# A change to a kernel

A Trainium2 kernel in raw Bass. Each change is traced through the code before it is run; then its result is given, and at the end why.

## The inputs

From the reference program:

~~~python
D_MODEL = 1024
BATCH = 1
SEQ = 1024
DEPTH = 1
CHUNK = 64
PLE_DIM = 256
EPS = 1e-6
LRU_WIDTH = D_MODEL // 2
LRU_BLOCKS = 8
LRU_BLOCK = LRU_WIDTH // LRU_BLOCKS
CONV_WIDTH = 4
LRU_C = 8.0
N_Q_HEADS = 8
N_KV_HEADS = 2
HEAD_DIM = 64
Q_GROUP = N_Q_HEADS // N_KV_HEADS
WINDOW = 128
WINDOW_CHUNKS = WINDOW // CHUNK
ATTN_WIDTH = N_Q_HEADS * HEAD_DIM
KV_WIDTH = N_KV_HEADS * HEAD_DIM
MIX_WIDTH = LRU_WIDTH + ATTN_WIDTH
IN_WIDTH = 2 * LRU_WIDTH + ATTN_WIDTH + 2 * KV_WIDTH
D_FF = 4 * D_MODEL
NEG_INF = -1e30
kernel_name = "hymba_rglru_swa_sink_alibi_block"
_drawn_inputs = setup_inputs
def setup_inputs(seed: int = 0) -> dict:
    key = jax.random.key(seed)
    ks = jax.random.split(key, 24)
    f32 = jnp.float32
    def nrm(k, shape, scale):
        return jax.random.normal(k, shape, f32) * scale
    def gain(k, shape):
        return 1.0 + 0.05 * jax.random.normal(k, shape, f32)
    a0 = jax.random.uniform(ks[10], (DEPTH, LRU_WIDTH), f32, 0.9, 0.999)
    base = a0 ** (1.0 / LRU_C)
    lam = jnp.log(base) - jnp.log1p(-base)
    return {
        "x": nrm(ks[0], (BATCH, SEQ, D_MODEL), 1.0),
        "p": nrm(ks[1], (DEPTH, BATCH, SEQ, PLE_DIM), 1.0),
        "g_mix": gain(ks[2], (DEPTH, D_MODEL)),
        "w_in": nrm(ks[3], (DEPTH, D_MODEL, IN_WIDTH), D_MODEL ** -0.5),
        "w_conv": nrm(ks[4], (DEPTH, CONV_WIDTH, LRU_WIDTH), CONV_WIDTH ** -0.5),
        "b_conv": nrm(ks[5], (DEPTH, LRU_WIDTH), 0.02),
        "w_lru_a": nrm(ks[6], (DEPTH, LRU_BLOCKS, LRU_BLOCK, LRU_BLOCK), LRU_BLOCK ** -0.5),
        "b_lru_a": nrm(ks[7], (DEPTH, LRU_WIDTH), 0.02),
        "w_lru_i": nrm(ks[8], (DEPTH, LRU_BLOCKS, LRU_BLOCK, LRU_BLOCK), LRU_BLOCK ** -0.5),
        "b_lru_i": nrm(ks[9], (DEPTH, LRU_WIDTH), 0.02),
        "lru_lambda": lam,
        "sinks": nrm(ks[11], (DEPTH, N_Q_HEADS), 0.5),
        "g_lru_out": gain(ks[12], (DEPTH, LRU_WIDTH)),
        "g_attn_out": gain(ks[13], (DEPTH, ATTN_WIDTH)),
        "w_out": nrm(ks[14], (DEPTH, MIX_WIDTH, D_MODEL), MIX_WIDTH ** -0.5),
        "g_ffn": gain(ks[15], (DEPTH, D_MODEL)),
        "w_ff1": nrm(ks[16], (DEPTH, D_MODEL, D_FF), D_MODEL ** -0.5),
        "w_ff2": nrm(ks[17], (DEPTH, D_FF, D_MODEL), D_FF ** -0.5),
        "g_ple": gain(ks[18], (DEPTH, D_MODEL)),
        "w_ple_gate": nrm(ks[19], (DEPTH, D_MODEL, D_MODEL), D_MODEL ** -0.5),
        "w_ple_proj": nrm(ks[20], (DEPTH, PLE_DIM, D_MODEL), PLE_DIM ** -0.5),
        "g_final": gain(ks[21], (D_MODEL,)),
    }
def setup_inputs(seed=0):
    import zlib
    import numpy as np
    out = dict(_drawn_inputs(seed))
    spreads = {}
    factors = {'b_lru_a': 21.369, 'b_lru_i': 8.0, 'g_ple': 25.929}
    for name, (base, spread) in spreads.items():
        noise = np.random.default_rng([zlib.crc32(name.encode()), seed]).standard_normal(out[name].shape)
        drawn = base * np.exp(spread * noise) if base else spread * noise
        out[name] = __import__('jax').numpy.asarray(drawn.astype(out[name].dtype))
    for name, factor in factors.items():
        out[name] = (out[name] * factor).astype(out[name].dtype)
    return out
~~~

## The kernel

This version passes the check below. Parts that the changes do not touch are left out, as marked.

~~~python
from contextlib import ExitStack
import numpy as np
import concourse.bass as bass
from concourse import mybir
F32 = mybir.dt.float32
F32R = mybir.dt.float32r
ALU = mybir.AluOpType
ACT = mybir.ActivationFunctionType
AX = mybir.AxisListType
P = 128
SEQ = 1024
D = 1024
KD = D // P
HALF = SEQ // 2
LRU = D // 2
LT = LRU // P
ATT = D // 2
HD = 64
NQ, NKV = 8, 2
CHUNK = 64
KVW = NKV * HD
IN_W = 2 * LRU + ATT + 2 * KVW
FF = 4 * D
PLE = 256
EPS = 1e-6
NEG_INF = -1e30
UNITS = SEQ // (2 * CHUNK)
PAD = CHUNK
PIECE = 2048
HP = PIECE // 2
QP = HP // 2
STAGES = 4
IN_PIECES = IN_W // 256
OUT_PIECES = 4
FF_BLOCK = 256
FF_BLOCKS = FF // FF_BLOCK
GATE_PIECES = D // 256
PARTS = ((0, HALF), (HALF, HALF // 2), (HALF + HALF // 2, HALF // 2))
LAST = len(PARTS) - 1
FF_FIRST = IN_PIECES + OUT_PIECES
GATE_FIRST = FF_FIRST + 2 * FF_BLOCKS
IN_GROUPS = 4 * IN_PIECES
L_GROUPS = 16
A_GROUPS = 16
L0 = IN_GROUPS
A0 = L0 + L_GROUPS
MAIN_GROUPS = A0 + A_GROUPS
IN_BANKS = 4
OUT_BANKS = 3
A_BANKS = (1, 2, 0, 3)
GATE_AT = [5, 9, 13, 17]
H_MIX, H_LRU, H_ATT, H_FFN, H_PLE = 0, 16, 24, 32, 48
SS_MIX, SS_LRU, SS_ATT, SS_FFN, SS_PLE, SS_FIN = 0, 2, 4, 6, 8, 10
SQ_TILES = [8, 8, 4, 4, 4, 4, 8, 8, 8, 8] + [KD] * len(PARTS)
SQ_BY = [sum(SQ_TILES[:n + 1]) for n in range(len(SQ_TILES))]
RING = 2
POOL_OUT, DVE_OUT = (6, 7), (0, 1, 2, 3, 4, 5)
OUT_AT = {14: ((0, 0), (1, 0)), 15: ((2, 0), (3, 0)), 16: ((4, 0),), 17: ((5, 0),), 18: ((6, 0),), 19: ((7, 0),),
          21: ((0, 1), (1, 1)), 22: ((2, 1), (3, 1), (4, 1)), 23: ((5, 1), (6, 1), (7, 1))}
LAST_STORES = (slice(0, 1), slice(1, 3), slice(6, 8), slice(3, 5), slice(5, 6))
RING_FREE = 2
VEC = {}
for _name, _n in (("g_mix", KD), ("w_conv", 4 * LT), ("b_conv", LT), ("b_lru_a", LT), ("b_lru_i", LT),
                  ("lru_lambda", LT), ("g_lru_out", LT), ("g_attn_out", LT), ("g_ffn", KD), ("g_ple", KD),
                  ("g_final", KD), ("sinks", 8)):
    VEC[_name] = slice(sum(v.stop - v.start for v in VEC.values()), sum(v.stop - v.start for v in VEC.values()) + _n)
NVEC = sum(v.stop - v.start for v in VEC.values())
def build(nc, x, p, vectors, gates_w, w_in, w_out, w_ff1, w_ff2, w_ple_gate, w_ple_proj, alibi, out):
    ctx = ExitStack()
    with ctx:
        KB = 1024
        base = -(-(nc.sbuf_base) // 32) * 32
        def at(name, offset, shape, dt=F32):
            return nc.alloc_sbuf_tensor_at(name, shape, dt, offset=base + offset)
        def sem(name):
            return ctx.enter_context(nc.semaphore(name))
        XT, HH, HL, WH, WL, ST = 0, 32 * KB, 64 * KB, 96 * KB, 112 * KB, 128 * KB
        T, Y, G, Q = 144 * KB, 160 * KB, 176 * KB, 192 * KB
        KV = 208 * KB
        xT = at("xT", XT, [P, KD, SEQ])
        h_hi = at("h_hi", HH, [P, KD, SEQ], F32R)
        h_lo = at("h_lo", HL, [P, KD, SEQ], F32R)
        w_hi = at("w_hi", WH, [P, 2, PIECE], F32R)
        w_lo = at("w_lo", WL, [P, 2, PIECE], F32R)
        stage = at("stage", ST, [P, STAGES, HP])
        gate_w = at("gate_w", Q, [P, 2, LT, P])
        sq = at("sq", T, [P, RING, HALF])
        acc = at("acc", T + 4 * KB, [P, SEQ])
        lru_r = at("lru_r", T, [P, SEQ])
        lru_i = at("lru_i", T + 4 * KB, [P, SEQ])
        lru_u = at("lru_u", T + 8 * KB, [P, SEQ])
        lru_x = at("lru_x", T + 12 * KB, [P, SEQ])
        yl = at("yl", Y, [P, LT, SEQ])
        gl = at("gl", G, [P, LT, SEQ])
        r_lru = at("r_lru", G + 4 * KB, [P, SEQ])
        qT = at("qT", Q, [P, SEQ // CHUNK, LT, CHUNK])
        kT = at("kT", KV, [P, PAD + SEQ])
        vT = at("vT", KV + 4 * (PAD + SEQ), [P, PAD + SEQ])
        v_win = at("v_win", T + 8 * KB, [P, SEQ // CHUNK, P])
        prob = at("prob", G, [P, 2, 1024])
        probT = at("probT", G + 8 * KB, [P, 1024])
        bias = at("bias", G + 12 * KB, [P, 512])
        scaled = at("scaled", T + 8 * KB, [P, 2, HALF])
        r_ffn = at("r_ffn", KV, [P, SEQ])
        u_hi = at("u_hi", Y, [P, 2, SEQ], F32R)
        u_lo = at("u_lo", Y + 8 * KB, [P, 2, SEQ], F32R)
        relu = at("relu", G, [P, 2, HALF])
        usq = at("usq", G + 4 * KB, [P, 2, HALF])
        pT = at("pT", G + 8 * KB, [P, 2, SEQ])
        pT_hi = at("pT_hi", T, [P, 2, SEQ], F32R)
        pT_lo = at("pT_lo", T + 8 * KB, [P, 2, SEQ], F32R)
        pw_hi = at("pw_hi", Q, [P, PIECE], F32R)
        pw_lo = at("pw_lo", Q + 8 * KB, [P, PIECE], F32R)
        gt = at("gt", G, [P, 2, HALF])
        r_fin = at("r_fin", KV, [P, SEQ])
        sq2 = at("sq2", G + 4 * KB, [P, RING, HALF])
        acc2 = at("acc2", KV + 4 * (PAD + SEQ), [P, SEQ])
        o_ring = at("o_ring", Y, [P, KD, HALF])
        at_byte = KV + 2 * 4 * (PAD + SEQ)
        small = {}
        for name, shape in (("r_mix", [P, SEQ]), ("ident", [P, P]), ("ones", [P, P]), ("vec", [P, NVEC]),
                            ("nsink", [P, 8]), ("eps", [P, 1]),
                            ("lam", [P, 6, LT]), ("nmax", [P, 2, 8]), ("smax", [P, 2, 8]),
                            ("esink", [P, 2, 8]), ("den", [P, 2, 8])):
            small[name] = at(name, at_byte, shape)
            at_byte += -(-4 * int(np.prod(shape[1:])) // 32) * 32
        r_mix, ident, ones, vec = (small[n] for n in ("r_mix", "ident", "ones", "vec"))
        nsink, eps, lam = (small[n] for n in ("nsink", "eps", "lam"))
        nmax, smax, esink, den = (small[n] for n in ("nmax", "smax", "esink", "den"))
        (v_mix, v_conv, v_bconv, v_ba, v_bi, v_lam, v_lru, v_att, v_ffn, v_ple, v_fin, sink) = (
            vec[:, VEC[n]] for n in VEC)
        c_tanh, c_exp = lam[:, 4, :], lam[:, 5, :]
        bank = [ctx.enter_context(nc.psum_tensor(f"bank{i}", [P, HALF], F32)) for i in range(8)]
        x_in = [sem(f"x_in{i}") for i in range(8)]
        stage_in = [sem(f"stage_in{i}") for i in range(STAGES)]
        vec_in, gatew_in, bias_in, p_in = sem("vec_in"), sem("gatew_in"), sem("bias_in"), sem("p_in")
        first_w_in, first_x_in, last_done = sem("first_w_in"), sem("first_x_in"), sem("last_done")
        first_high, first_low = sem("first_high"), sem("first_low")
        out_ready = [sem(f"out_ready{k}") for k in range(KD)]
        out_done = [sem(f"out_done{pair}") for pair in range(KD // 2)]
        consts, w_split, sq_used, p_ready, pool_chain = (
            sem(n) for n in ("consts", "w_split", "sq_used", "p_ready", "pool_chain"))
        main_done, gates_done, ss_done, vt_done, s_done, pt_done, o_done, ff1_done, ff2_done, gate_done, ple_done = (
            sem(n) for n in ("main_done", "gates_done", "ss_done", "vt_done", "s_done", "pt_done", "o_done",
                             "ff1_done", "ff2_done", "gate_done", "ple_done"))
        w_high, h_high, sq_done, rms_done, lam_exp, gates_sig, lru_tanh, lru_exp, lru_root = (
            sem(n) for n in ("w_high", "h_high", "sq_done", "rms_done", "lam_exp", "gates_sig", "lru_tanh",
                             "lru_exp", "lru_root"))
        gelu_done, vt_read, exp_done, pt0_read, u_high, pp_high, gate_sig, x_scaled = (
            sem(n) for n in ("gelu_done", "vt_read", "exp_done", "pt0_read", "u_high", "pp_high", "gate_sig",
                             "x_scaled"))
        dve_chain, lam_abs, lam_ready, h_ready, main_free, conv_done, lru_m2, state_done = (
            sem(n) for n in ("dve_chain", "lam_abs", "lam_ready", "h_ready", "main_free", "conv_done", "lru_m2",
                             "state_done"))
        y_done, y_normed, s_read, max_done, den_done, pt1_read, o_read, pads_ready = (
            sem(n) for n in ("y_done", "y_normed", "s_read", "max_done", "den_done", "pt1_read", "o_read",
                             "pads_ready"))
        relu_done, u_sq, u_ready, y_added, pp_ready, gate_scaled, x_gated, fin_ready = (
            sem(n) for n in ("relu_done", "u_sq", "u_ready", "y_added", "pp_ready", "gate_scaled", "x_gated",
                             "fin_ready"))
        def half(hf):
            return slice(hf * HALF, (hf + 1) * HALF)
        def ffn_number(k, hf):
            return H_FFN + 8 * (k // 4) + 4 * hf + k % 4
        def q_tile(j, hf):
            return qT[:, hf * 8:(hf + 1) * 8, j, :]
        def by_chunk(ap):
            return ap.rearrange("p (c q) -> p c q", q=CHUNK)
        def slot(n):
            return (n - (n > GATE_FIRST)) % 2
        def main_bank(g):
            if g < L0:
                return bank[g % IN_BANKS], g - IN_BANKS if g >= IN_BANKS else None
            if g < A0:
                i = (g - L0) % OUT_BANKS
                if g - L0 < OUT_BANKS:
                    return bank[i], max(q for q in range(L0) if q % IN_BANKS == i)
                return bank[i], g - OUT_BANKS
            i = A_BANKS[(g - A0) % 4]
            if g - A0 < 4:
                return bank[i], max(q for q in range(L0, A0) if (q - L0) % OUT_BANKS == i) if i < OUT_BANKS else None
            return bank[i], g - 4
        def piece_free(eng, n):
            if n < IN_PIECES:
                eng.wait_ge(main_done, 4 * (n + 1))
            else:
                eng.wait_ge(main_done, IN_GROUPS + 8 * (n - IN_PIECES + 1))
        def tokens(part):
            return slice(PARTS[part][0], sum(PARTS[part]))
        def span(n):
            return (half(n % 2), HALF) if n < SS_FIN else (tokens(n - SS_FIN), PARTS[n - SS_FIN][1])
        def ring_tile(ring, q):
            return ring[:, q % RING, :] if q < SQ_BY[SS_FIN] else ring[:, q % RING, 0:PARTS[LAST][1]]
        def result(k, part):
            first, width = PARTS[part]
            return o_ring[:, k, first % HALF:first % HALF + width]
        def add_square(eng, n, i, ring, total):
            q = SQ_BY[n] - SQ_TILES[n] + i
            if n >= 2 and i == 0:
                eng.wait_ge(ss_done, n - 1)
            eng.wait_ge(sq_done, q + 1)
            if q >= 1:
                eng.wait_ge(sq_used, q)
            dst, src = total[:, span(n)[0]], ring_tile(ring, q)
            if i == 0:
                eng.tensor_copy(dst, src).then_inc(sq_used, 1)
            else:
                eng.tensor_tensor(dst, dst, src, ALU.add).then_inc(sq_used, 1)
        block = ctx.enter_context(nc.Block())
        @block.sync
        def _(sp):
            def load_x(i):
                hf, k = i // 4, 2 * (i % 4)
                sp.dma_start(xT[:, k:k + 2, half(hf)], x.rearrange("(k p) t -> p k t", p=P)[:, k:k + 2, half(hf)]
                             ).then_inc(x_in[i], 16)
            def load_half(s, src):
                if s >= STAGES:
                    sp.wait_ge(w_split, s - STAGES + 1)
                sp.dma_start(stage[:, s % STAGES, :], src).then_inc(stage_in[s % STAGES], 16)
            def load_piece(n, w, i):
                for h in range(2):
                    load_half(2 * n + h, w[i, h])
            sp.dma_start(stage[:, 0, 0:QP], w_in[0, 0, :, 0:QP]).then_inc(first_w_in, 16)
            sp.dma_start(vec[:, :], vectors).then_inc(vec_in, 16)
            sp.dma_start(xT[:, 0, half(0)], x[0:P, half(0)]).then_inc(first_x_in, 16)
            sp.dma_start(stage[:, 0, QP:HP], w_in[0, 0, :, QP:HP]).then_inc(stage_in[0], 16)
            sp.dma_start(xT[:, 1, half(0)], x[P:2 * P, half(0)]).then_inc(x_in[0], 16)
            load_x(1)
            load_half(1, w_in[0, 1])
            load_x(2)
            for i in range(3, 8):
                load_x(i)
            for n in range(1, IN_PIECES):
                load_piece(n, w_in, n)
                if n == 1:
                    sp.dma_start(gate_w[:, :, :, :], gates_w).then_inc(gatew_in, 16)
            load_piece(IN_PIECES, w_out, 0)
            sp.wait_ge(y_done, LT)
            sp.dma_start(bias[:, :], alibi).then_inc(bias_in, 16)
            for i in range(1, OUT_PIECES):
                load_piece(IN_PIECES + i, w_out, i)
            with sp.Fori(0, FF_BLOCKS) as b:
                for i in range(4):
                    s0 = 2 * FF_FIRST + i
                    sp.wait_ge(w_split, 4 * b + (s0 - STAGES + 1))
                    sp.dma_start(stage[:, s0 % STAGES, :], (w_ff1 if i < 2 else w_ff2)[b, i % 2]
                                 ).then_inc(stage_in[s0 % STAGES], 16)
            for i in range(1 + GATE_PIECES * len(PARTS)):
                if i == 1:
                    load_piece(GATE_FIRST + i, w_ple_proj, 0)
                else:
                    load_piece(GATE_FIRST + i, w_ple_gate, (0 if i == 0 else i - 1) % GATE_PIECES)
            out_tiles = out.rearrange("(k p) t -> p k t", p=P)
            for part in range(LAST):
                for pair in range(KD // 2):
                    k = 2 * pair
                    sp.wait_ge(out_ready[k], part + 1)
                    sp.wait_ge(out_ready[k + 1], part + 1)
                    sp.dma_start(out_tiles[:, k:k + 2, tokens(part)], result(slice(k, k + 2), part)
                                 ).then_inc(out_done[pair], 16)
            for run in LAST_STORES:
                for k in range(run.start, run.stop):
                    sp.wait_ge(out_ready[k], LAST + 1)
                sp.dma_start(out_tiles[:, run, tokens(LAST)], result(run, LAST)).then_inc(last_done, 16)
            for pair in range(KD // 2):
                sp.wait_ge(out_done[pair], 16 * LAST)
            sp.wait_ge(last_done, 16 * len(LAST_STORES))
        @block.gpsimd
        def _(pool):
            pool.memset(ident[:, :], 0.0).then_inc(pool_chain, 1)
            pool.memset(ones[:, :], 1.0).then_inc(consts, 1)
            pool.memset(eps[:, :], EPS).then_inc(consts, 1)
            pool.wait_ge(pool_chain, 1)
            pool.affine_select(out=ident[:, :], in_=ident[:, :], compare_op=ALU.not_equal, fill=1.0,
                               base=0, pattern=[[-1, P]], channel_multiplier=1).then_inc(consts, 1)
            def low(s, dst=None):
                n = s // 2
                pool.wait_ge(w_high, s + 1)
                o = (s % 2) * HP
                lo, hi = (w_lo[:, slot(n), o:o + HP], w_hi[:, slot(n), o:o + HP]) if dst is None else dst
                pool.tensor_tensor(lo, stage[:, s % STAGES, :], hi, ALU.subtract).then_inc(w_split, 1)
            def sums(n, ring, total):
                for i in range(SQ_TILES[n]):
                    add_square(pool, n, i, ring, total)
            def probs(u):
                pool.wait_ge(den_done, u + 1)
                e = prob[:, u % 2, :].rearrange("p (b k) -> p b k", k=P)
                pool.tensor_tensor(e, e, den[:, u % 2, :].unsqueeze(2).to_broadcast([P, 8, P]),
                                   ALU.mult).then_inc(p_ready, 1)
            pool.wait_ge(w_split, 1)
            low(1)
            for i in range(2, KD):
                add_square(pool, SS_MIX + 1, i, sq, acc)
            for n in range(2, IN_PIECES):
                low(2 * n)
                low(2 * n + 1)
                if n == 5:
                    sums(SS_LRU, sq, acc)
                    sums(SS_LRU + 1, sq, acc)
            low(2 * 7)
            low(2 * 7 + 1)
            probs(0)
            probs(1)
            low(2 * 8)
            low(2 * 8 + 1)
            for p_ in range(8):
# ... lines 307 to 346 left out
        def _(pe):
            def passes(o, whi, wlo, hh, hl, first, last):
                pe.matmul(o, whi, hh, start=first, stop=False)
                pe.matmul(o, whi, hl, start=False, stop=False)
                return pe.matmul(o, wlo, hh, start=False, stop=last)
# ... lines 352 to 385 left out
            def sum_rows(n, total, b):
                pe.wait_ge(sq_used, SQ_BY[n])
                if n >= 1:
                    pe.wait_ge(rms_done, n)
                tok, width = span(n)
                pe.matmul(bank[b][:, 0:width], ones[:, :], total[:, tok], start=True, stop=True
                          ).then_inc(ss_done, 1)
            def gates(j):
                pe.wait_ge(gatew_in, 16)
                pe.wait_ge(conv_done, j + 1)
                for hf in range(2):
                    for i in range(2):
                        b = 4 + 2 * hf + i
                        if j >= 1:
                            pe.wait_ge(gates_sig, 4 * (j - 1) + 2 * hf + i + 1)
                        else:
                            pe.wait_ge(rms_done, SS_MIX + 2)
                        pe.matmul(bank[b][:, :], gate_w[:, i, j, :], lru_x[:, half(hf)], start=True, stop=True
                                  ).then_inc(gates_done, 1)
            def turn_v(i):
                pe.wait_ge(main_free, 4 * 4 + 4)
                pe.wait_ge(pads_ready, 2)
                if i >= 2:
                    pe.wait_ge(vt_read, i - 1)
                else:
                    pe.wait_ge(gates_sig, 16)
                for c in range(4 * i, 4 * i + 4):
                    last = pe.transpose(bank[6 + i % 2][:, (c % 4) * P:(c % 4 + 1) * P],
                                        vT[:, c * CHUNK:c * CHUNK + P], ident[:, :])
                last.then_inc(vt_done, 1)
            def scores(u):
                pe.wait_ge(main_free, IN_GROUPS - (0 if u >= UNITS // 2 else 2))
                for g in range(NKV):
                    if u >= 1:
                        pe.wait_ge(s_read, 2 * (u - 1) + g + 1)
                    else:
                        pe.wait_ge(rms_done, SS_LRU + 2)
                    r = slice(g * HD, (g + 1) * HD)
                    for cp in range(2):
# ... lines 425 to 430 left out
            def turn_p(u):
                pe.wait_ge(p_ready, u + 1)
                for g in range(NKV):
                    if u >= 1:
                        pe.wait_ge(pt0_read if g == 0 else pt1_read, u)
                    else:
                        pe.wait_ge(vt_read, 4)
                    for i in range(4):
                        last = pe.transpose(bank[6 + g][:, i * P:(i + 1) * P],
                                            prob[:, u % 2, (4 * g + i) * P:(4 * g + i + 1) * P], ident[:, :])
                    last.then_inc(pt_done, 1)
# ... lines 442 to 460 left out
            for g in range(4, IN_GROUPS):
# ... lines 462 to 465 left out
                if g in (22, 23):
                    sum_rows(SS_LRU + g - 22, acc, 5)
                if 21 <= g < 25:
                    turn_v(g - 21)
# ... lines 470 to 494 left out
            def ff1(b, hf, m):
                j = 2 * hf + m
                if j == 0:
                    pe.wait_ge(w_split, 4 * b + 2 * (FF_FIRST + 1))
                pe.wait_ge(relu_done, 4 * b + (j + 1))
                for k in range(KD):
                    c = k * 256 + m * P
                    hh, hl = h_hi[:, k, half(hf)], h_lo[:, k, half(hf)]
                    last = passes(bank[j][:, :], w_hi[:, n1, c:c + P], w_lo[:, n1, c:c + P], hh, hl,
                                  k == 0, k == KD - 1)
                last.then_inc(ff1_done, 1)
# ... lines 506 to 583 left out
        def _(act):
            def high(s, dst=None):
                n = s // 2
                act.wait_ge(stage_in[s % STAGES], stage_count(s))
                o = (s % 2) * HP
                hi = w_hi[:, slot(n), o:o + HP] if dst is None else dst
                act.activation(hi, stage[:, s % STAGES, :], ACT.Copy).then_inc(w_high, 1)
            def stage_count(s):
                return 16 * (s // STAGES + 1)
            def split_high(i, src, scale, k, hf):
                dst = h_hi[:, k, half(hf)]
                if H_ATT <= i < H_FFN:
                    dst = by_chunk(dst)
                if scale is None:
                    act.activation(dst, src, ACT.Copy).then_inc(h_high, 1)
                else:
                    act.activation(dst, src, ACT.Copy, scale=scale).then_inc(h_high, 1)
            def square(q, ring, src):
                if q >= RING:
                    act.wait_ge(sq_used, q - RING + 1)
                dst = ring_tile(ring, q)
                if SQ_BY[SS_LRU + 1] <= q < SQ_BY[SS_ATT + 1]:
                    dst = by_chunk(dst)
                act.activation(dst, src, ACT.Square).then_inc(sq_done, 1)
            def root(n, b, dst, width):
                act.wait_ge(ss_done, n + 1)
                tok, cols = span(n)
                act.activation(dst[:, tok], bank[b][:, 0:cols], ACT.Sqrt, bias=eps[:, 0:1],
                               scale=1.0 / width).then_inc(rms_done, 1)
# ... lines 613 to 625 left out
                        act.wait_ge(stage_in[0], 16)
                        act.activation(w_hi[:, 0, QP:HP], stage[:, 0, QP:HP], ACT.Copy).then_inc(w_high, 1)
                    if hf == 0 and k == 2:
                        high(1)
                    if hf == 1 and k == 3:
                        root(SS_MIX, 7, r_mix, D)
            root(SS_MIX + 1, 7, r_mix, D)
            act.wait_ge(w_high, 4)
            act.wait_ge(lam_abs, 1)
            act.activation(lam[:, 1, :], lam[:, 0, :], ACT.Exp, scale=-1.0).then_inc(lam_exp, 1)
            def lru_gates(j):
                if j >= 1:
                    act.wait_ge(state_done, j)
                for hf in range(2):
                    for i, (dst, bv) in enumerate(((lru_r, v_ba), (lru_i, v_bi))):
                        act.wait_ge(gates_done, 4 * j + 2 * hf + i + 1)
                        act.activation(dst[:, half(hf)], bank[4 + 2 * hf + i][:, :], ACT.Sigmoid,
                                       bias=bv[:, j:j + 1]).then_inc(gates_sig, 1)
                act.wait_ge(lam_ready, 1)
                act.wait_ge(gates_sig, 4 * j + 4)
                act.activation(lru_u[:, :], lru_r[:, :], ACT.Tanh, scale=c_tanh[:, j:j + 1]).then_inc(lru_tanh, 1)
                act.wait_ge(lru_tanh, j + 1)
                act.activation(lru_r[:, :], lru_r[:, :], ACT.Exp, scale=c_exp[:, j:j + 1]).then_inc(lru_exp, 1)
            for g in range(IN_GROUPS):
                P_, r = g // 4, g % 4
                if r == 0 and P_ >= 1:
                    n = P_ + 1
                    piece_free(act, n - 2)
                    high(2 * n)
                    high(2 * n + 1)
                if g in GATE_AT:
                    lru_gates(GATE_AT.index(g))
                if g - 1 in GATE_AT:
                    j = GATE_AT.index(g - 1)
                    act.wait_ge(lru_m2, j + 1)
                    act.activation(lru_u[:, :], lru_u[:, :], ACT.Sqrt).then_inc(lru_root, 1)
                if g in (15, 18):
                    for j in (2 * (g == 18), 2 * (g == 18) + 1):
                        act.wait_ge(main_free, 12 if g == 15 else 16)
                        act.activation(gl[:, j, :], gl[:, j, :], ACT.Gelu_apprx_tanh).then_inc(gelu_done, 1)
                if g in (20, 21):
                    hf = g - 20
                    act.wait_ge(state_done, LT)
                    for j in range(LT):
                        act.wait_ge(y_done, j + 1)
                        square(SQ_BY[SS_LRU + hf] - 4 + j, sq, yl[:, j, half(hf)])
                if g in (22, 23):
                    root(SS_LRU + g - 22, 5, r_lru, LRU)
                if 21 <= g < 25:
                    i = g - 21
                    act.wait_ge(vt_done, i + 1)
                    act.wait_ge(state_done, LT)
                    act.activation(v_win[:, 4 * i:4 * i + 4, :], bank[6 + i % 2][:, :].rearrange(
                        "p (c d) -> p c d", d=P), ACT.Copy).then_inc(vt_read, 1)
            def exps(u):
                act.wait_ge(max_done, u + 1)
                for i in range(8):
                    e = prob[:, u % 2, i * P:(i + 1) * P]
                    act.activation(e, e, ACT.Exp, bias=nmax[:, u % 2, i:i + 1],
                                   accum_out=den[:, u % 2, i:i + 1]).then_inc(exp_done, 1)
                act.activation(esink[:, u % 2, :], smax[:, u % 2, :], ACT.Exp).then_inc(exp_done, 1)
            def lru_high(hf):
                act.wait_ge(main_done, IN_GROUPS - 2 + 2 * hf)
                for j in range(LT):
                    act.wait_ge(y_normed, 4 * hf + j + 1)
                    split_high(H_LRU + 4 * hf + j, yl[:, j, half(hf)], None, j, hf)
            lru_high(0)
            exps(0)
            lru_high(1)
            exps(1)
            piece_free(act, 6)
            high(2 * 8)
            high(2 * 8 + 1)
            for u in range(UNITS):
                act.wait_ge(pt_done, 2 * u + 1)
                if u >= 1:
                    act.wait_ge(o_done, u)
                act.activation(probT[:, 0:512], bank[6][:, :], ACT.Copy).then_inc(pt0_read, 1)
                if u == 4:
                    piece_free(act, 7)
                    high(2 * 9)
                    high(2 * 9 + 1)
                if u + 2 < UNITS:
                    exps(u + 2)
                if u in (5, 6):
                    for j in (2 * (u - 5), 2 * (u - 5) + 1):
                        split_high(H_ATT + j, q_tile(j, 0), v_att[:, j:j + 1], LT + j, 0)
                        square(SQ_BY[SS_ATT] - 4 + j, sq, q_tile(j, 0))
            root(SS_ATT, 4, r_mix, ATT)
            act.wait_ge(o_read, UNITS)
            for j in range(LT):
                split_high(H_ATT + 4 + j, q_tile(j, 1), v_att[:, j:j + 1], LT + j, 1)
            for j in range(LT):
                square(SQ_BY[SS_ATT + 1] - 4 + j, sq, q_tile(j, 1))
            piece_free(act, 8)
            high(2 * 10)
            high(2 * 10 + 1)
            root(SS_ATT + 1, 5, r_mix, ATT)
            act.dma_start(pT[:, :, :], p.rearrange("(k q) t -> q k t", q=P)).then_inc(p_in, 16)
            def ffn_high(k, hf):
                act.wait_ge(main_free, A0 + 8 * (k // 4) + 4 * hf + k % 4 + 1)
                if k == 0:
                    act.wait_ge(main_done, A0)
                if k == 4:
                    act.wait_ge(main_done, MAIN_GROUPS - 4 + 4 * hf)
                split_high(ffn_number(k, hf), xT[:, k, half(hf)], v_ffn[:, k:k + 1], k, hf)
            def ffn_square(k, hf):
                act.wait_ge(main_free, A0 + 8 * (k // 4) + 4 * hf + k % 4 + 1)
                square(SQ_BY[SS_FFN + hf] - 8 + k, sq, xT[:, k, half(hf)])
            for k in range(4):
                ffn_square(k, 0)
                ffn_high(k, 0)
            piece_free(act, 9)
            high(2 * FF_FIRST)
            high(2 * FF_FIRST + 1)
            for k in range(4):
                ffn_high(k, 1)
            for k in range(4, KD):
                ffn_square(k, 0)
                ffn_high(k, 0)
            for k in range(4):
                ffn_square(k, 1)
            root(SS_FFN, 7, r_ffn, D)
            for k in range(4, KD):
                ffn_high(k, 1)
                ffn_square(k, 1)
            def ff_high(b, i):
                s0 = 2 * FF_FIRST + 2 + i
                n0, o = s0 // 2, (s0 % 2) * HP
                act.wait_ge(stage_in[s0 % STAGES], 16 * b + stage_count(s0))
                act.activation(w_hi[:, n0 % 2, o:o + HP], stage[:, s0 % STAGES, :], ACT.Copy).then_inc(w_high, 1)
            def ff_block(b, first):
                act.wait_ge(y_added, 16 * b + 4)
                ff_high(b, 0)
                ff_high(b, 1)
                for j in range(4):
                    hf, m = j // 2, j % 2
                    if first and j == 2:
                        root(SS_FFN + 1, 7, r_ffn, D)
                    act.wait_ge(relu_done, 4 * b + (4 + j + 1))
                    act.activation(u_hi[:, m, half(hf)], relu[:, j % 2, :], ACT.Square).then_inc(u_high, 1)
                ff_high(b, 2)
                ff_high(b, 3)
# ... lines 769 to 775 left out
            def ple_high(hf):
                for k in range(KD):
                    act.wait_ge(y_added, 4 + 16 * (FF_BLOCKS - 1) + KD * hf + k + 1)
                    split_high(H_PLE + KD * hf + k, xT[:, k, half(hf)], v_ple[:, k:k + 1], k, hf)
                    square(SQ_BY[SS_PLE + hf] - 8 + k, sq2, xT[:, k, half(hf)])
            def project_high():
                s0 = 2 * (GATE_FIRST + 1)
                for s in (s0, s0 + 1):
                    high(s, pw_hi[:, (s % 2) * HP:(s % 2 + 1) * HP])
            def gate_high(n):
                high(2 * n)
                high(2 * n + 1)
# ... lines 788 to 793 left out
            def sigmoid(q):
                act.wait_ge(gate_scaled, q + 1)
                g = gt[:, q % 2, 0:PARTS[q // KD][1]]
                act.activation(g, g, ACT.Sigmoid).then_inc(gate_sig, 1)
            def final_square(q):
                act.wait_ge(x_gated, 2 * (q + 1))
                square(SQ_BY[SS_FIN - 1] + q, sq2, xT[:, q % KD, tokens(q // KD)])
            def final_scale(k):
                act.wait_ge(sq_done, SQ_BY[SS_FIN + LAST - 1] + k + 1)
                x_k = xT[:, k, tokens(LAST)]
                act.activation(x_k, x_k, ACT.Copy, scale=v_fin[:, k:k + 1]).then_inc(x_scaled, 1)
# ... lines 805 to 822 left out
        def _(dve):
            chained = [0]
            def link(ins):
                chained[0] += 1
                ins.then_inc(dve_chain, 1)
                dve.wait_ge(dve_chain, chained[0])
            def split_low(i, src, scale, k, hf):
                dve.wait_ge(h_high, i + 1)
                o, hi = h_lo[:, k, half(hf)], h_hi[:, k, half(hf)]
                if H_ATT <= i < H_FFN:
                    o, hi = by_chunk(o), by_chunk(hi)
                if scale is None:
                    dve.tensor_tensor(o, src, hi, ALU.subtract).then_inc(h_ready, 1)
                else:
                    dve.scalar_tensor_tensor(out=o, in0=src, scalar=scale, in1=hi, op0=ALU.mult,
                                             op1=ALU.subtract).then_inc(h_ready, 1)
            def invert(n, dst):
                dve.wait_ge(rms_done, n + 1)
                link(dve.reciprocal(dst[:, span(n)[0]], dst[:, span(n)[0]]))
            def evac(g):
                n, hf, m = g // 4, (g % 4) // 2, g % 2
                dve.wait_ge(main_done, g + 1)
                if n < 2:
                    dst = yl[:, 2 * n + m, half(hf)]
                elif n < 4:
                    dst = gl[:, 2 * (n - 2) + m, half(hf)]
                elif n == 4:
                    dst = (kT, vT)[m][:, PAD + hf * HALF:PAD + (hf + 1) * HALF]
                else:
                    dst = q_tile(2 * (n - 5) + m, hf)
                src, r = main_bank(g)[0][:, :], r_mix[:, half(hf)]
                if n >= 5:
                    src, r = by_chunk(src), by_chunk(r)
                dve.tensor_tensor(dst, src, r, ALU.mult).then_inc(main_free, 1)
# ... lines 857 to 877 left out
                link(dve.tensor_scalar(lru_x[:, :], yl[:, j, :], v_conv[:, 12 + j:13 + j], v_bconv[:, j:j + 1],
                                       ALU.mult, ALU.add))
                for s in (1, 2, 3):
                    c = 4 * (3 - s) + j
                    ins = dve.scalar_tensor_tensor(out=lru_x[:, s:], in0=yl[:, j, 0:SEQ - s],
                                                   scalar=v_conv[:, c:c + 1], in1=lru_x[:, s:],
                                                   op0=ALU.mult, op1=ALU.add)
                    if s < 3:
                        link(ins)
                    else:
                        ins.then_inc(conv_done, 1)
            def decays(j):
                dve.wait_ge(lru_exp, j + 1)
                link(dve.scalar_tensor_tensor(out=lru_u[:, :], in0=lru_r[:, :], scalar=1.0, in1=lru_u[:, :],
                                              op0=ALU.add, op1=ALU.mult))
                link(dve.tensor_scalar(lru_r[:, :], lru_u[:, :], -1.0, 1.0, ALU.mult, ALU.add))
                link(dve.scalar_tensor_tensor(out=lru_u[:, :], in0=lru_r[:, :], scalar=1.0, in1=lru_u[:, :],
                                              op0=ALU.add, op1=ALU.mult))
                dve.tensor_scalar(lru_u[:, :], lru_u[:, :], 1e-34, None, ALU.max).then_inc(lru_m2, 1)
                dve.wait_ge(conv_done, j + 1)
                link(dve.tensor_tensor(lru_x[:, :], lru_i[:, :], lru_x[:, :], ALU.mult))
            def states(j):
                dve.wait_ge(lru_root, j + 1)
                link(dve.tensor_tensor(lru_x[:, :], lru_x[:, :], lru_u[:, :], ALU.mult))
                dve.tensor_tensor_scan(yl[:, j, :], lru_r[:, :], lru_x[:, :], 0.0, ALU.mult, ALU.add
                                       ).then_inc(state_done, 1)
            dve.memset(kT[:, 0:PAD], 0.0).then_inc(pads_ready, 1)
            dve.memset(vT[:, 0:PAD], 0.0).then_inc(pads_ready, 1)
            dve.wait_ge(first_high, 1)
            dve.tensor_tensor(w_lo[:, 0, 0:QP], stage[:, 0, 0:QP], w_hi[:, 0, 0:QP], ALU.subtract
                              ).then_inc(first_low, 1)
            dve.wait_ge(vec_in, 16)
            for k in range(KD):
                split_low(H_MIX + k, xT[:, k, half(0)], v_mix[:, k:k + 1], k, 0)
                add_square(dve, SS_MIX, k, sq, acc)
                if k == 0:
                    dve.wait_ge(w_high, 1)
                    dve.tensor_tensor(w_lo[:, 0, QP:HP], stage[:, 0, QP:HP], w_hi[:, 0, QP:HP], ALU.subtract
                                      ).then_inc(w_split, 1)
            dve.scalar_tensor_tensor(out=lam[:, 0, :], in0=v_lam, scalar=-1.0, in1=v_lam, op0=ALU.mult,
                                     op1=ALU.max).then_inc(lam_abs, 1)
            link(dve.tensor_scalar(nsink[:, :], sink, -1.0, None, ALU.mult))
            for k in range(KD):
                split_low(H_MIX + KD + k, xT[:, k, half(1)], v_mix[:, k:k + 1], k, 1)
                if k < 2:
                    add_square(dve, SS_MIX + 1, k, sq, acc)
                if k in (2, 3):
                    w_k = [w[:, 1, (k - 2) * HP:(k - 1) * HP] for w in (w_hi, w_lo)]
                    dve.wait_ge(stage_in[k], 16)
                    dve.wait_ge(w_high, k)
                    dve.wait_ge(w_split, k)
                    dve.tensor_copy(w_k[0], stage[:, k, :]).then_inc(w_high, 1)
                    dve.wait_ge(w_high, k + 1)
                    dve.tensor_tensor(w_k[1], stage[:, k, :], w_k[0], ALU.subtract).then_inc(w_split, 1)
                if k == 7:
                    invert(SS_MIX, r_mix)
            evac(0)
            evac(1)
            invert(SS_MIX + 1, r_mix)
            evac(2)
            evac(3)
            conv(0)
            decay()
            def multiply_y(j):
                dve.wait_ge(gelu_done, j + 1)
                dve.wait_ge(state_done, j + 1)
                dve.tensor_tensor(yl[:, j, :], yl[:, j, :], gl[:, j, :], ALU.mult).then_inc(y_done, 1)
            def norm_y(hf):
                invert(SS_LRU + hf, r_lru)
                for j in range(LT):
                    dve.wait_ge(sq_done, SQ_BY[SS_LRU + hf] - 3 + j)
                    dve.scalar_tensor_tensor(out=yl[:, j, half(hf)], in0=yl[:, j, half(hf)],
                                             scalar=v_lru[:, j:j + 1], in1=r_lru[:, half(hf)],
                                             op0=ALU.mult, op1=ALU.mult).then_inc(y_normed, 1)
            def low_y(hf):
                for j in range(LT):
                    dve.wait_ge(y_normed, 4 * hf + j + 1)
                    split_low(H_LRU + 4 * hf + j, yl[:, j, half(hf)], None, j, hf)
            def softmax_front(u):
                if u >= 2:
                    dve.wait_ge(pt_done, 2 * (u - 1))
                s = prob[:, u % 2, :]
                for g in range(NKV):
                    dve.wait_ge(s_done, 2 * u + g + 1)
                    dve.scalar_tensor_tensor(
                        out=s[:, g * 512:(g + 1) * 512].rearrange("p (c k) -> p c k", c=2),
                        in0=bank[4 + g][:, :].rearrange("p (c k) -> p c k", c=2), scalar=HD ** -0.5,
                        in1=bias[:, g * 256:(g + 1) * 256].unsqueeze(1).to_broadcast([P, 2, 256]),
                        op0=ALU.mult, op1=ALU.add).then_inc(s_read, 1)
                dve.wait_ge(s_read, 2 * u + 2)
                blocks = s.rearrange("p (b k) -> p b k", k=P)
                if u == 0:
                    for g in range(NKV):
                        link(dve.memset(s[:, g * 512:g * 512 + 256].rearrange("p (a k) -> p a k", a=2)[:, :, 0:PAD],
                                        NEG_INF))
                nm, sm = nmax[:, u % 2, :], smax[:, u % 2, :]
                link(dve.tensor_reduce(nm, blocks, AX.X, ALU.max))
                link(dve.scalar_tensor_tensor(out=nm, in0=nm, scalar=-1.0, in1=nsink[:, :], op0=ALU.mult,
                                              op1=ALU.min))
                dve.tensor_tensor(sm, sink, nm, ALU.add).then_inc(max_done, 1)
            def softmax_sum(u):
                dve.wait_ge(exp_done, 9 * (u + 1))
                d = den[:, u % 2, :]
                link(dve.tensor_tensor(d, d, esink[:, u % 2, :], ALU.add))
                dve.reciprocal(d, d).then_inc(den_done, 1)
            def read_o(u):
                dve.wait_ge(o_done, u + 1)
                dve.tensor_copy(qT[:, 2 * u:2 * u + 2, :, :],
                                bank[3][:, :].rearrange("p (c j q) -> p c j q", c=2, q=CHUNK)).then_inc(o_read, 1)
            def add_l(g):
                n, hf, m = g // 8, (g % 8) // 4, g % 4
                dve.wait_ge(main_done, L0 + g + 1)
                dst = xT[:, 4 * n + m, half(hf)]
                dve.tensor_tensor(dst, main_bank(L0 + g)[0][:, :], dst, ALU.add).then_inc(main_free, 1)
            for g in range(4, IN_GROUPS - 2):
                if g + 1 in GATE_AT[1:]:
                    conv(GATE_AT.index(g + 1))
                evac(g)
                if g - 1 in GATE_AT:
                    decays(GATE_AT.index(g - 1))
                if g - 2 in GATE_AT:
                    states(GATE_AT.index(g - 2))
                if g == 17:
                    multiply_y(0)
                    multiply_y(1)
                if g == 20:
                    multiply_y(2)
                    multiply_y(3)
                if g == 24:
                    norm_y(0)
            low_y(0)
            dve.wait_ge(bias_in, 16)
            dve.wait_ge(y_done, LT)
            softmax_front(0)
            norm_y(1)
            softmax_sum(0)
            softmax_front(1)
            evac(IN_GROUPS - 2)
            evac(IN_GROUPS - 1)
            low_y(1)
            for u in range(UNITS):
                if u >= 1:
                    read_o(u - 1)
                if u + 1 < UNITS:
                    softmax_sum(u + 1)
                add_l(2 * u)
                dve.wait_ge(pt_done, 2 * u + 2)
                if u >= 1:
                    dve.wait_ge(o_done, u)
                dve.tensor_copy(probT[:, 512:1024], bank[7][:, :]).then_inc(pt1_read, 1)
                if u + 2 < UNITS:
                    softmax_front(u + 2)
                add_l(2 * u + 1)
                if u == 6:
                    for j in range(LT):
                        split_low(H_ATT + j, q_tile(j, 0), v_att[:, j:j + 1], LT + j, 0)
                        add_square(dve, SS_ATT, j, sq, acc)
            invert(SS_ATT, r_mix)
            read_o(UNITS - 1)
            for j in range(LT):
                split_low(H_ATT + 4 + j, q_tile(j, 1), v_att[:, j:j + 1], LT + j, 1)
            def add_a(g):
                n, hf, m = g // 8, (g % 8) // 4, g % 4
                dve.wait_ge(main_done, A0 + g + 1)
                s = scaled[:, g % 2, :]
                link(dve.tensor_tensor(s, main_bank(A0 + g)[0][:, :], r_mix[:, half(hf)], ALU.mult))
                dst = xT[:, 4 * n + m, half(hf)]
                dve.tensor_tensor(dst, dst, s, ALU.add).then_inc(main_free, 1)
            def ffn_low(k, hf):
                split_low(ffn_number(k, hf), xT[:, k, half(hf)], v_ffn[:, k:k + 1], k, hf)
            add_a(0)
            for j in range(LT):
                add_square(dve, SS_ATT + 1, j, sq, acc)
            for g in range(1, 4):
                add_a(g)
            invert(SS_ATT + 1, r_mix)
            for g in range(4, A_GROUPS):
                if g < 8:
                    ffn_low(g - 4, 0)
                elif g < 12:
                    ffn_low(g - 8, 1)
                else:
                    ffn_low(g - 8, 0)
                add_a(g)
            for k in range(4, KD):
                ffn_low(k, 1)
            invert(SS_FFN, r_ffn)
            dve.sem_inc(u_sq, RING_FREE)
            dve.sem_inc(u_ready, RING_FREE)
            dve.sem_inc(u_high, RING_FREE)
            def hidden(b, j):
                hf, m = j // 2, j % 2
                dve.wait_ge(ff1_done, 4 * b + (j + 1))
                dve.wait_ge(u_high, 4 * b + (j - 1 + RING_FREE))
                dve.wait_ge(u_sq, 4 * b + (j - 1 + RING_FREE))
                dve.scalar_tensor_tensor(out=relu[:, j % 2, :], in0=bank[j][:, :], scalar=0.0,
                                         in1=r_ffn[:, half(hf)], op0=ALU.max, op1=ALU.mult).then_inc(relu_done, 1)
                dve.wait_ge(relu_done, 4 * b + (4 + j + 1))
                dve.wait_ge(u_ready, 4 * b + (j - 1 + RING_FREE))
                dve.tensor_tensor(usq[:, j % 2, :], relu[:, j % 2, :], relu[:, j % 2, :], ALU.mult
                                  ).then_inc(u_sq, 1)
                dve.wait_ge(u_sq, 4 * b + (RING_FREE + j + 1))
                dve.wait_ge(u_high, 4 * b + (RING_FREE + j + 1))
                dve.tensor_tensor(u_lo[:, m, half(hf)], usq[:, j % 2, :], u_hi[:, m, half(hf)],
                                  ALU.subtract).then_inc(u_ready, 1)
            def add_ff(b, q):
                hf, m = q // KD, q % KD
                dve.wait_ge(ff2_done, 16 * b + (q + 1))
                dst = xT[:, m, half(hf)]
                dve.tensor_tensor(dst, bank[4 + q % 4][:, :], dst, ALU.add).then_inc(y_added, 1)
            for j in range(4):
                if j == 2:
                    invert(SS_FFN + 1, r_ffn)
                hidden(0, j)
            for q in range(16):
# ... lines 1093 to 1106 left out
            for q in range(16):
                add_ff(FF_BLOCKS - 1, q)
                if q >= KD:
                    k = q - KD
                    split_low(H_PLE + k, xT[:, k, half(0)], v_ple[:, k:k + 1], k, 0)
            invert(SS_PLE, r_mix)
            def gate_scale(q):
                part, width = q // KD, PARTS[q // KD][1]
                dve.wait_ge(gate_done, q + 1)
                if q >= 2:
                    dve.wait_ge(x_gated, 2 * (q - 1))
                dve.tensor_tensor(gt[:, q % 2, 0:width], bank[q % 2][:, 0:width], r_mix[:, tokens(part)], ALU.mult
                                  ).then_inc(gate_scaled, 1)
            def gate_add(q):
                width, x_q = PARTS[q // KD][1], xT[:, q % KD, tokens(q // KD)]
                g = gt[:, q % 2, 0:width]
                dve.wait_ge(gate_sig, q + 1)
                dve.wait_ge(ple_done, q + 1)
                dve.tensor_tensor(g, bank[2 + q % 2][:, 0:width], g, ALU.mult).then_inc(x_gated, 1)
                dve.wait_ge(x_gated, 2 * q + 1)
                dve.tensor_tensor(x_q, x_q, g, ALU.add).then_inc(x_gated, 1)
            def out_tile(k, part):
                if part > 0:
                    dve.wait_ge(out_done[k // 2], 16)
                dve.scalar_tensor_tensor(out=result(k, part), in0=xT[:, k, tokens(part)], scalar=v_fin[:, k:k + 1],
                                         in1=r_fin[:, tokens(part)], op0=ALU.mult, op1=ALU.mult
                                         ).then_inc(out_ready[k], 1)
            for q in range(len(PARTS) * KD):
# ... lines 1135 to 1142 left out
                if k == 5:
                    invert(SS_PLE + 1 + part, r_mix if part == 0 else r_fin)
                for i, before in OUT_AT.get(q, ()):
                    out_tile(i, before)
# ... lines 1147 to 1155 left out
def kernel(**inputs):
# ... lines 1157 to 1159 left out
    def pieces(w, kt):
        rows, cols = w.shape
        c = PIECE // kt
        w = w.reshape(rows // (kt * P), 2, kt // 2, P, cols // c, c)
        return np.ascontiguousarray(w.transpose(0, 4, 1, 3, 2, 5).reshape(-1, 2, P, HP))
# ... lines 1165 to 1193 left out
    dist = np.abs(CHUNK + np.tile(np.arange(CHUNK), 2)[:, None] - np.arange(2 * CHUNK)[None, :])
# ... lines 1195 to 1197 left out
    args = {n: nc.dram_tensor(f"in_{n}", a.shape, mybir.dt.from_np(a.dtype), kind="ExternalInput").ap()
            for n, a in arrays.items()}
    out = nc.dram_tensor("out_x", (D, SEQ), F32, kind="ExternalOutput").ap()
# ... lines 1201 to 1204 left out
~~~

## The check

Each version is built for the chip and then run in the instruction-level simulator with its race detector on. The run must end, and the outputs must be finite and agree with the reference within bounds. A version can fail by a data race, a semaphore race, a deadlock, NaN or inf, wrong values, a read of memory that it has not written, or a refusal by the build. The simulator fills memory that was never written with NaN and refuses most reads of bytes that still belong to an earlier tile.

## Change 1, to the kernel above

~~~diff
--- before.py
+++ after.py
@@ -92,7 +92,7 @@
         lru_x = at("lru_x", T + 12 * KB, [P, SEQ])
         yl = at("yl", Y, [P, LT, SEQ])
         gl = at("gl", G, [P, LT, SEQ])
-        r_lru = at("r_lru", G + 4 * KB, [P, SEQ])
+        r_lru = at("r_lru", G + 12 * KB, [P, SEQ])
         qT = at("qT", Q, [P, SEQ // CHUNK, LT, CHUNK])
         kT = at("kT", KV, [P, PAD + SEQ])
         vT = at("vT", KV + 4 * (PAD + SEQ), [P, PAD + SEQ])
@@ -235,7 +235,7 @@
                 if n == 1:
                     sp.dma_start(gate_w[:, :, :, :], gates_w).then_inc(gatew_in, 16)
             load_piece(IN_PIECES, w_out, 0)
-            sp.wait_ge(y_done, LT)
+            sp.wait_ge(y_normed, LT)
             sp.dma_start(bias[:, :], alibi).then_inc(bias_in, 16)
             for i in range(1, OUT_PIECES):
                 load_piece(IN_PIECES + i, w_out, i)
@@ -691,8 +691,8 @@
                     split_high(H_LRU + 4 * hf + j, yl[:, j, half(hf)], None, j, hf)
             lru_high(0)
             exps(0)
+            exps(1)
             lru_high(1)
-            exps(1)
             piece_free(act, 6)
             high(2 * 8)
             high(2 * 8 + 1)
@@ -943,7 +943,6 @@
                 dve.wait_ge(state_done, j + 1)
                 dve.tensor_tensor(yl[:, j, :], yl[:, j, :], gl[:, j, :], ALU.mult).then_inc(y_done, 1)
             def norm_y(hf):
-                invert(SS_LRU + hf, r_lru)
                 for j in range(LT):
                     dve.wait_ge(sq_done, SQ_BY[SS_LRU + hf] - 3 + j)
                     dve.scalar_tensor_tensor(out=yl[:, j, half(hf)], in0=yl[:, j, half(hf)],
@@ -1004,14 +1003,16 @@
                     multiply_y(2)
                     multiply_y(3)
                 if g == 24:
+                    invert(SS_LRU, r_lru)
                     norm_y(0)
             low_y(0)
             dve.wait_ge(bias_in, 16)
             dve.wait_ge(y_done, LT)
             softmax_front(0)
-            norm_y(1)
+            invert(SS_LRU + 1, r_lru)
             softmax_sum(0)
             softmax_front(1)
+            norm_y(1)
             evac(IN_GROUPS - 2)
             evac(IN_GROUPS - 1)
             low_y(1)
~~~

### Trace

1. The diff, hunk by hunk.
 - `r_lru` moves from `G + 4 * KB` to `G + 12 * KB`.
 - The sync wait before the `bias` load becomes `y_normed >= LT` instead of `y_done >= LT`.
 - On ACT, `exps(1)` comes ahead of `lru_high(1)`.
 - `norm_y` loses its `invert`.
 - On DVE, `invert(SS_LRU, r_lru)` stands before `norm_y(0)`. `invert(SS_LRU + 1, r_lru)` takes the old place of `norm_y(1)`, which moves behind `softmax_front(1)`.

2. Bytes in G (16 KB).
 - `gl` takes four 4 KB rows.
 - `prob[:,0]` is G+0..4, `prob[:,1]` G+4..8, `probT` G+8..12.
 - `bias` holds 512 floats, G+12..14.
 - New `r_lru`: tokens 0..511 at G+12..14, tokens 512..1023 at G+14..16.
 So its first half shares bytes with `bias`, and the whole shares `gl[:,3]`. `pT` later covers G+8..16. The move stays inside G.

3. Can `root(SS_LRU, 5, r_lru, LRU)` overwrite `gl[:,3]` before `multiply_y(3)` reads it? That root runs on ACT at g=22. At g=20 and 21, ACT executed `act.wait_ge(y_done, j + 1)` up to j=3, so `y_done` was 4 and all four multiplies had completed. The Gelu write to `gl[:,3]` was itself awaited by `multiply_y` through `gelu_done`. Both halves of `r_lru` are written after that point, so the old contents are dead.

4. Can the `bias` DMA land on `r_lru` half 0 while it is live? Half 0 is written by root, inverted by DVE, and read by the four instructions of `norm_y(0)`, each incrementing `y_normed`. Sync waits for 4, the count when the fourth read completes. Increments 5..8 come from `norm_y(1)`, which DVE issues after `dve.wait_ge(bias_in, 16)`; they cannot supply any of the first four. With the old `y_done` wait this overlap would have been open; the second hunk covers it. `gl[:,3]` is ordered too, since `norm_y(0)` waits on `sq_done`, whose squares waited for `y_done`.

5. Does `bias` reach half 1? It ends at G+14, where half 1 starts. `probT` ends at G+12. Half 1 therefore survives `softmax_front(0)`, `softmax_sum(0)` and `softmax_front(1)`, until the delayed `norm_y(1)`.

6. `softmax_front(1)` writes `prob[:,1]`, G+4..8, formerly `r_lru`. With the new address those bytes only held `gl[:,1]`, last read by `multiply_y(1)`; `dve.wait_ge(y_done, LT)` precedes it. The reordering meets no live data.

7. Inverts. `invert(2, r_lru)` waits `rms_done` 3 and touches `span(2)`, half 0. `invert(3, r_lru)` waits 4 and touches half 1. Each is linked through `dve_chain`, so the later reads are ordered by a semaphore; the Trainium skill ("VectorE: DVE Perf Modes") says the drain alone does not protect such a read. Each half is inverted once.

8. Is there a cycle through sync? Pieces 0..6 and 7 (halves up to 15) are queued before the new wait. `norm_y(0)` follows `evac(24)`, which uses piece 6. Half 15 needs `w_split` 12, which pool reaches after `low(11)`. ACT's `high(14)` and `high(15)` at g=24 use stages loaded already. `bias` and piece 8 are wanted only afterwards, so the later DMA closes no loop.

9. Is there a cycle between ACT and DVE? DVE runs front(0), invert, sum(0) (`exp_done` 9), front(1), `norm_y(1)`, evac 26 and 27, `low_y(1)`. ACT runs `lru_high(0)`, `exps(0)`, `exps(1)` (`max_done` 2), `lru_high(1)`. sum(0) needs only `exps(0)`; `exps(1)` needs front(1), which needs `s_done` 4; `norm_y(1)` needs squares long complete. `low_y(1)` then meets `h_high` 21..24. `softmax_sum(1)` waits `exp_done` 18 and comes after. The body of `scores` and its call sites are partly left out, but its printed waits are `main_free` 26, `s_read` and `rms_done` 4, none from `norm_y(1)`; `low_y(1)` followed front(1) before too.

10. Late reuse: `pT` is loaded by ACT after `lru_high(1)` waited `y_normed` 8, so every read of `r_lru` has ended. `yl` half 1 is rewritten only behind its `sq_done` wait, and `lru_high(1)` still waits for `y_normed` 5..8 per tile.

11. No fault was found. The riskiest access is the `bias` DMA onto `r_lru` half 0, closed by `sp.wait_ge(y_normed, LT)`. The remaining doubt is PE's hidden issue order around `scores(1)`. The forecast is a pass.

Verdict before the run: it passes the check (chance of passing: 93 in 100).

### Result

The version passed the check.

## Why change 1 passed

A near version read memory that it had not written, or went out of bounds:

~~~text
RuntimeError: Attempt to read data for sbuf tensor r_lru_64 (id: 21) accessed memory that's potentially conflicting with
  - prob_69 (line 74, 
~~~

From that version to this one:

~~~diff
--- before.py
+++ after.py
@@ -93,5 +93,5 @@
         yl = at("yl", Y, [P, LT, SEQ])
         gl = at("gl", G, [P, LT, SEQ])
-        r_lru = at("r_lru", G + 4 * KB, [P, SEQ])
+        r_lru = at("r_lru", G + 12 * KB, [P, SEQ])
         qT = at("qT", Q, [P, SEQ // CHUNK, LT, CHUNK])
         kT = at("kT", KV, [P, PAD + SEQ])
@@ -236,5 +236,5 @@
                     sp.dma_start(gate_w[:, :, :, :], gates_w).then_inc(gatew_in, 16)
             load_piece(IN_PIECES, w_out, 0)
-            sp.wait_ge(y_done, LT)
+            sp.wait_ge(y_normed, LT)
             sp.dma_start(bias[:, :], alibi).then_inc(bias_in, 16)
             for i in range(1, OUT_PIECES):
~~~

The delayed `norm_y(1)` reads `r_lru` tokens 512 to 1023 after `softmax_front(1)` has written `prob[:, 1]`, at G+4 to G+8 KB.

The near version had the same order but kept `r_lru` at `G + 4 * KB`. Its half 1 was then G+6 to G+8, so the scores of `g = 1` overwrote it before the read. The message names a read of `r_lru_64` that conflicts with `prob_69`. That `norm_y(1)` is the reading instruction is likely, since the printed part names only the tensors.

In the kernel before the change, `norm_y(1)` stood ahead of `softmax_front(1)`.

Here `r_lru = at("r_lru", G + 12 * KB, [P, SEQ])` moves half 1 to G+14 to G+16, past `prob`, `probT` and the end of `bias` at G+14. The move puts half 0 onto `bias`. `sp.wait_ge(y_normed, LT)` holds that load until the four reads of `norm_y(0)` complete. Increments 5 to 8 cannot supply the count, because DVE first waits for `bias_in`. The new address with the old `y_done` wait was not run; the code then orders nothing between the load and those reads.

The rule comes from the code and the message: bytes shared by two names must not be rewritten under one name while data written there under the other is still to be read.

On a chip. No chip run of this version is shown, and a pass in the simulator leaves that open.

The trace in hindsight. The forecast was right. Steps 4, 5 and 6 decided it: the `bias` load waits for `y_normed` 4, half 1 starts where `bias` ends, and `softmax_front(1)` no longer writes over `r_lru`. The recount agrees: `IN_PIECES` is 7, halves up to 15 are queued before the wait, half 15 needs `w_split` 12, `low_y(1)` waits for `h_high` 21 to 24, and `scores` waits for `main_free` 26 while `u` is below 4. Step 9 rested partly on `scores`, whose body and call sites are partly left out; the pass settles that doubt and the one in step 11 for the simulator. Step 6 could have said that the old address would have failed under the new order, which the near run shows.

To carry over. When a read is moved behind another stage and its buffer gets a new address, check in bytes what that stage writes over the old and the new place. For each new overlap, check that the overwriting load is ordered after the last old reads, as by a wait on a count that cannot be reached before they complete.
